# A change to a kernel

A Trainium2 kernel in Tile for eight cores. Each change is traced through the code before it is run; then its result is given, and at the end why.

## The inputs

From the reference program:

~~~python
D_MODEL = 1024
BATCH = 1
SEQ = 128
DEPTH = 2
DEC_BATCH = 1
DEC_SEQ = 256
PAST_LEN = 128
GRID_W = 64
HEAD_DIM = 64
D_ATT = D_MODEL // 2
D_CMLP = D_MODEL // 4
D_CONV = D_MODEL - D_ATT - D_CMLP
D_MIX = D_ATT + D_CMLP + D_CONV
H_ATT = D_ATT // HEAD_DIM
H_CMLP = D_CMLP // HEAD_DIM
CHUNK = 128
CONV_W = 3
NA_KH = 8
NA_KW = 16
NA_QB = 16
NA_KB = 32
D_IN = 3 * D_ATT + 2 * D_CMLP + 3 * D_CONV
D_FF = 2816
N_EXPERTS = 8
TOP_K = 2
N_MOD = 6
EPS = 1e-6
NEG_INF = -1e30
N_DENSE = (DEPTH + 1) // 2
N_MOE = DEPTH // 2
kernel_name = "hybrid_natten_gmlp_shortconv_dit_step"
_drawn_inputs = setup_float32
def setup_float32(seed: int = 0) -> dict:
    key = jax.random.key(0)
    ks = jax.random.split(key, 24)
    nrm = lambda k, shape, s: jax.random.normal(k, shape, jnp.float32) * s
    cache_shape = (DEC_BATCH, DEPTH, PAST_LEN, H_ATT, HEAD_DIM)
    return {
        'x_prompt': nrm(ks[0], (BATCH, SEQ, D_MODEL), 1.0),
        'x_sample': nrm(ks[1], (DEC_BATCH, DEC_SEQ, D_MODEL), 1.0),
        'cache_k': nrm(ks[2], cache_shape, 1.0),
        'cache_v': nrm(ks[3], cache_shape, 1.0),
        'c': nrm(ks[4], (DEC_BATCH, D_MODEL), 1.0),
        'c_ctx': nrm(ks[5], (D_MODEL,), 1.0),
        'w_ada': nrm(ks[6], (DEPTH, D_MODEL, N_MOD * D_MODEL), 0.5 * D_MODEL ** -0.5),
        'b_ada': nrm(ks[7], (DEPTH, N_MOD * D_MODEL), 0.01),
        'norm_g': 1.0 + nrm(ks[8], (DEPTH, 4, D_MODEL), 0.01),
        'w_in': nrm(ks[9], (DEPTH, D_MODEL, D_IN), D_MODEL ** -0.5),
        'w_out': nrm(ks[10], (DEPTH, D_MIX, D_MODEL), D_MIX ** -0.5),
        'rpb': nrm(ks[11], (DEPTH, H_ATT, 2 * NA_KH - 1, 2 * NA_KW - 1), 0.1),
        'g_v': 1.0 + nrm(ks[12], (DEPTH, D_CMLP), 0.01),
        'w_s': nrm(ks[13], (DEPTH, H_CMLP, CHUNK, CHUNK), CHUNK ** -0.5),
        'b_s': 1.0 + nrm(ks[14], (DEPTH, H_CMLP, CHUNK), 0.01),
        'w_conv': nrm(ks[15], (DEPTH, D_CONV, CONV_W), CONV_W ** -0.5),
        'w_ffn_gu': nrm(ks[16], (N_DENSE, D_MODEL, 2 * D_FF), D_MODEL ** -0.5),
        'w_ffn_d': nrm(ks[17], (N_DENSE, D_FF, D_MODEL), D_FF ** -0.5),
        'w_router': nrm(ks[18], (N_MOE, D_MODEL, N_EXPERTS), D_MODEL ** -0.5),
        'w_moe_gu': nrm(ks[19], (N_MOE, N_EXPERTS, D_MODEL, 2 * D_FF), D_MODEL ** -0.5),
        'w_moe_d': nrm(ks[20], (N_MOE, N_EXPERTS, D_FF, D_MODEL), D_FF ** -0.5),
    }
def setup_float32(seed=0):
    import zlib
    import numpy as np
    out = dict(_drawn_inputs(seed))
    spreads = {}
    factors = {'rpb': 200.0,
     'g_v': 141.561,
     'b_s': 200.0,
     'cache_k': 8.0,
     'cache_v': 5.527,
     'norm_g': 2.875}
    for name, (base, spread) in spreads.items():
        noise = np.random.default_rng([zlib.crc32(name.encode()), seed]).standard_normal(out[name].shape)
        drawn = base * np.exp(spread * noise) if base else spread * noise
        out[name] = __import__('jax').numpy.asarray(drawn.astype(out[name].dtype))
    for name, factor in factors.items():
        out[name] = (out[name] * factor).astype(out[name].dtype)
    return out
def setup_inputs():
    return {k: jnp.asarray(v).astype(jnp.bfloat16) for k, v in setup_float32(0).items()}
~~~

## The kernel

This version passes the check below. Parts that the changes do not touch are left out, as marked.

~~~python
import itertools
import numpy as np
import ml_dtypes
import concourse.bass as bass
from concourse import mybir
from concourse.libnrt import get_dma_mask_from_physical
from concourse.replica_groups import PhysicalAddress, logical_to_physical_core_id
BF = mybir.dt.bfloat16
F32 = mybir.dt.float32
I32 = mybir.dt.int32
ALU = mybir.AluOpType
AF = mybir.ActivationFunctionType
AX = mybir.AxisListType
GROUPS = [list(range(8))]
ALL = ("core_a", "core_b", "hbm")
PAIR = ("core_a", "core_b")
EPS = 1e-6
def input_shard_spec():
    return {
        "cache_k": (None, None, None, ALL, None),
        "cache_v": (None, None, None, ALL, None),
        "c": (None, ALL),
# ... lines 23 to 31 left out
def _window_mask():
    c = np.arange(64)
    start = np.clip(c - 8, 0, 48)
    valid = (c[None, :] >= start[:, None]) & (c[None, :] < start[:, None] + 16)
    m = np.where(valid, 0.0, -1e30).astype(np.float32)
    return np.tile(m, (2, 4)).astype(ml_dtypes.bfloat16)
def kernel(tc, ins, outs):
    nc = tc.nc
    V, S, G, T, SP = nc.vector, nc.scalar, nc.gpsimd, nc.tensor, nc.sync
    W = 384
    SYNC = mybir.DependencyInfo(mybir.DependencyClass.Sync, mybir.DependencyReason.DATA)
# ... lines 43 to 45 left out
    iota_d = nc.inline_tensor(np.tile(np.arange(1, W + 1), (128, 1)).astype(np.float16))
    tab_d = nc.inline_tensor(np.concatenate([np.eye(8), np.tile(7 - np.arange(8), (8, 1)), np.tile(np.arange(8), (8, 1))], 1).astype(np.float32))
    scr = [nc.dram_tensor(f"toep{l}", [64, 7, 128], BF) for l in range(2)]
    pid = SP.partition_id()
    with (
        tc.manual_schedule(),
        tc.sbuf_pool(name="keep", bufs=1) as keep,
        tc.sbuf_pool(name="ring", bufs=18) as ring,
        tc.sbuf_pool(name="tmp", bufs=2) as tmp,
        tc.psum_pool(name="ps", bufs=8) as psum_main,
    ):
        psp = [psum_main]
        def ps(shape, dt=F32):
            n = int(np.prod(shape[1:]))
            full = psp[0].tile([128, 512 if dt == F32 else 1024], dt, name="ps", tag="ps")
            v = full[: shape[0], :n]
            if len(shape) == 3:
                v = v.rearrange("p (a b) -> p a b", a=shape[1])
            elif len(shape) == 4:
                v = v.rearrange("p (a b c) -> p a b c", a=shape[1], b=shape[2])
            return v
        def kt(shape, dt, name, tag=None):
            return keep.tile(shape, dt, name=name, tag=tag or name)
# ... lines 69 to 96 left out
        def table(func):
            S.activation(dmy[:, 1:2], dmy[:, 0:1], func)
# ... lines 99 to 102 left out
        def load_ada(l, j):
            t = ring.tile([128, 2048], BF, name="w", tag="w")
            d = SP.dma_start(out=t[:], in_=ins["w_ada"][l, :, j * 2048:(j + 1) * 2048])
            wada[l, j] = t
            return d
# ... lines 108 to 113 left out
        stg1 = kt([96, 128], BF, "stg1", tag="stg1")
        xr = kt([128, 3, 1024], BF, "xr", tag="b0")
        SP.dma_start(out=xr[:, 0, :], in_=ins["x_prompt"][0])
        for t in range(2):
# ... lines 118 to 125 left out
        def after(dma, send):
            tc.add_manual_dep(dma.ins, send, SYNC, reason="keep the DMA engines free for the exchange")
        def load_win(l, dep, mid=lambda: None):
            t = tmp.tile([128, 8, 352], BF, name="win", tag="win", bufs=1)
# ... lines 130 to 140 left out
        def load_wout(l, dep=None, js=(0, 1, 2, 3)):
            ts = []
            w = ins["w_out"]
            for j in js:
                t = ring.tile([128, 2, 1024], BF, name="w", tag="w")
                d = SP.dma_start(out=t[0:64], in_=w[l, 128 * j:128 * j + 128, :].rearrange("(r p) n -> p r n", p=64))
                if j == js[0] and dep:
                    after(d, dep)
                SP.dma_start(out=t[64:96], in_=w[l, 512 + 64 * j:512 + 64 * j + 64, :].rearrange("(r p) n -> p r n", p=32))
                SP.dma_start(out=t[96:128], in_=w[l, 768 + 64 * j:768 + 64 * j + 64, :].rearrange("(r p) n -> p r n", p=32))
                ts.append(t)
            return ts
# ... lines 153 to 155 left out
        NF = (12, 10)
        def moe_tile(j):
            if j < 2:
                return am1w[:, j]
            if j == 12:
                return kt([128, 2, 1024], BF, "wx", tag="fs")
            if j == 13:
                return hall[:].rearrange("p a b c -> p (a b c)")[:, 0:2048].rearrange("p (k c) -> p k c", k=2)
            if j == 14:
                ahead.append(ring.tile([128, 8, 256], BF, name="w", tag="w"))
            if j == 18:
                return ahead[0]
            return ring.tile([128, 8, 256] if is_up(j) else [128, 2, 1024], BF, name="w", tag="w")
        def is_up(j):
            return j < 12 or 18 <= j < 28
# ... lines 171 to 190 left out
        def w_up(e, f):
            b, h = e * 18 + f // 2 * 2, (f % 2) * 128
            return moe_w[b][:, :, h:h + 128], moe_w[b + 1][:, :, h:h + 128]
        def w_down(e, f):
            return moe_w[e * 18 + NF[e] + f // 2][:, f % 2, :]
# ... lines 196 to 212 left out
        def load_toep(l, eng=SP):
            for h in range(2):
                for t in range(2):
                    src = bass.AP(scr[l], (3 - 2 * t - h) * 128 + 63, [[7 * 128 - 1, 64], [128, 4], [1, 64]])
                    eng.dma_start(out=toep2[h * 64:h * 64 + 64, l, t, :].rearrange("p (a b) -> p a b", a=4), in_=src)
        def mask_toep(l):
            G.tensor_tensor(toep2[:, l], toep2[:, l], mask[:].unsqueeze(1).broadcast_to([128, 2, 256]), ALU.add)
        def load_params_a():
            for l in range(2):
                SP.dma_start(out=scr[l][:, :, :], in_=pad[:, l])
            SP.dma_start(out=ckr[:], in_=ins["cache_k"][0, :, :, 0, :].rearrange("l t d -> t l d"))
            SP.dma_start(out=mask[:], in_=mask_d[:, :])
        def load_params_b():
            load_toep(0)
            load_ada(0, 1)
            SP.dma_start(out=wcv[:], in_=ins["w_conv"][:, :, :].rearrange("l c j -> c l j"))
            SP.dma_start(out=wsr[:], in_=ins["w_s"][:, 0].rearrange("l p q -> p l q"))
            SP.dma_start(out=gvb2[:], in_=ins["g_v"][:, :].unsqueeze(0).broadcast_to([128, 2, 32]))
            load_ada(0, 2)
            SP.dma_start(out=cv2[:], in_=ins["cache_v"][0, :, :, 0, :].rearrange("l t d -> t l d"))
            for l in range(2):
                SP.dma_start(out=bsr2[:, l, :].rearrange("p (c q) -> p c q", c=3), in_=ins["b_s"][l, 0:1, :].unsqueeze(1).broadcast_to([1, 3, 128]))
            SP.dma_start(out=xo[0:16, :], in_=ins["x_prompt"][0, bass.ds(pid * 16, 16), :])
            SP.dma_start(out=xo[16:48, :], in_=ins["x_sample"][0, bass.ds(pid * 32, 32), :])
        def load_moe_params():
            SP.dma_start(out=tri[:], in_=tri_d[:, :])
            SP.dma_start(out=iot[:], in_=iota_d[:, :])
            SP.dma_start(out=own[:], in_=tab_d[bass.ds(pid, 1), :].broadcast_to([128, 24]))
            SP.dma_start(out=wrr[:], in_=ins["w_router"][0].rearrange("(k p) e -> p k e", p=128))
        def warm(n):
            p = ps([128, 512])
            for _ in range(n):
                T.matmul(p, lhsT=ones, rhs=wide[:], start=True, stop=True)
        with tc.collective(replica_groups=GROUPS, shared_outs=[b[:] for b in shared], sems=8) as cc:
            semi = itertools.cycle(range(8))
            def send(dst, src, pat, kind="repeat"):
                sem = cc.sems[next(semi)]
                inc = cc.remote_dma_broadcast_einops(dst, src, remote_sem=sem, **{kind: pat})
                cc.wait_inc(sem, inc, acquire=[dst])
                return cc.last_trigger.ins.name
# ... lines 253 to 257 left out
            def ada_part(l, j, msend, off):
                p = ps([128, 16, 4])
                w = wada[l, j]
                for n in range(16):
                    T.matmul(p[:, n, :], lhsT=w[:, n * 128:(n + 1) * 128], rhs=chl[:], start=True, stop=True)
                return V.tensor_reduce(msend[:, off:off + 32].rearrange("p (n s) -> p n s", s=2),
                                p.rearrange("p n (h s) -> p n s h", h=2), AX.X, ALU.add)
            def ada_sum(l, i0, i1, recv):
                n = (i1 - i0) * 16
                mv = mod[l][:, i0:i1].rearrange("p i d s -> p (i d s)")
                V.tensor_reduce(mv, recv[:].rearrange("p r f -> p f r"), AX.X, ALU.add)
                bv = bT[:, l * 48 + i0 * 8:l * 48 + i1 * 8]
                V.tensor_tensor(mod[l][:, i0:i1].rearrange("p i d s -> p (i d) s"),
                                mod[l][:, i0:i1].rearrange("p i d s -> p (i d) s"),
                                bv.unsqueeze(2).broadcast_to([128, n // 2, 2]), ALU.add)
# ... lines 273 to 277 left out
            ss = kt([128, 3], F32, "ss")
            xn = kt([128, 3, 1024], BF, "xn", tag="b1")
            S.activation(xn[:, 0, :], xr[:, 0, :], AF.Square, accum_out=ss[:, 0:1])
            V.scalar_tensor_tensor(xn[:, 1, :], xr[:, 1, :], 1.0, xr[:, 1, :], ALU.mult, ALU.mult, accum_out=ss[:, 1:2])
# ... lines 282 to 294 left out
            def root_recip(out, mean, scale=1.0):
                S.activation(out, mean, AF.Abs_reciprocal_sqrt, bias=epst[:mean.shape[0]], scale=scale)
            def rsqrt_mean(out, in_, scale, n):
                t = tmp.tile([128, 3], F32, name="rsm", tag="rsm")
                V.tensor_scalar(t[:in_.shape[0], :n], in_, scale, EPS, ALU.mult, ALU.add)
                G.tensor_tensor(out, t[:in_.shape[0], :n], mhalf[:in_.shape[0], :n], ALU.pow)
# ... lines 301 to 305 left out
            def gb(l, f):
                return gT[:, l, f, :].unsqueeze(2).broadcast_to([128, 8, 2])
# ... lines 308 to 315 left out
            for k in range(8):
                for t in range(3):
                    for i in range(2):
                        T.matmul(pxn[k][:, t * 128:(t + 1) * 128], lhsT=xr[:, t, k * 128:(k + 1) * 128], rhs=dx[:, t, i, :], start=i == 0, stop=i == 1)
            hT0 = kt([128, 8, 384], BF, "hT0", tag="b2")
            for k in range(8):
                p = pxn[k]
# ... lines 323 to 335 left out
            def trans_k(l):
                p = ps([64, 128], BF)
                T.transpose(p, ckr[:, l, :], ident[:])
                V.tensor_copy(kcT[l][:], p)
            def trans_w(l):
                p = ps([128, 128], BF)
                T.transpose(p, wsr[:, l, :], ident[:])
                V.tensor_copy(wsT[l][:], p)
            def conv_diag(l):
                for j in range(3):
                    V.tensor_scalar(dw[l][:, j, :], ident[0:32, 0:32], wcf[:, l, j:j + 1], None, ALU.mult)
            def mix_params(l):
                V.scalar_tensor_tensor(Af[l][:], mod[l][:, 4], 1.0, gb(l, 2), ALU.add, ALU.mult)
                V.tensor_tensor(Gm[l][:], mod[l][:, 2], gb(l, 1), ALU.mult)
                V.tensor_tensor(Gf[l][:], mod[l][:, 5], gb(l, 3), ALU.mult)
            def split(fn):
                for s, a, b in ((0, 0, 16), (1, 16, 48)):
                    last = fn(s, slice(a, b))
                return last
            def mulvec(out, in_, vec):
                split(lambda s, c: V.tensor_tensor(out[:, :, c], in_[:, :, c], vec[:, :, s:s + 1].broadcast_to([128, 8, c.stop - c.start]), ALU.mult))
            def sum_sq(src):
                sq = tmp.tile([128, 8, 48], BF, name="sq", tag="sq", bufs=1)
                S.activation(sq[:], src, AF.Square)
                return sq
            def rms_col(sq):
                pc = ps([48, 1])
                for k in range(8):
                    T.matmul(pc, lhsT=sq[:, k, :], rhs=onem[:, 0:1], start=k == 0, stop=k == 7)
                r = tmp.tile([48, 1], F32, name="rr", tag="rr")
                root_recip(r[:], pc)
                return r
            def rms_wide(sq):
                pr = ps([128, 48])
                for k in range(8):
                    T.matmul(pr, lhsT=onem[:], rhs=sq[:, k, :], start=k == 0, stop=k == 7)
                r = tmp.tile([128, 48], F32, name="rw", tag="rw")
                S.activation(r[:], pr, AF.Abs_reciprocal_sqrt, bias=epst[:])
                return lambda n=8: r[:].unsqueeze(1).broadcast_to([128, n, 48])
            def gated(out, sq, pieces, vec, done=lambda k0, k1: None):
                prev = None
                for emit, k0, k1 in pieces:
                    y = emit(k0, k1)
                    if prev:
                        done(*prev)
                    prev = k0, k1
                    S.activation(sq[:, k0:k1], y, AF.Square)
                    split(lambda s, c: V.tensor_tensor(out[:, k0:k1, c], y[:, :, c],
                                                       vec[:, k0:k1, s:s + 1].broadcast_to([128, k1 - k0, c.stop - c.start]), ALU.mult))
                done(*prev)
            def residual(pieces, Gvec):
                sq = tmp.tile([128, 8, 48], BF, name="sq", tag="sq", bufs=1)
                yg = tmp.tile([128, 8, 48], F32, name="e0", tag="e0")
                gated(yg, sq, pieces, Gvec)
                warm(1)
                r = rms_wide(sq)
                warm(4)
                V.tensor_tensor(yg[:], yg[:], r(), ALU.mult)
                V.tensor_tensor(xT[:], xT[:], yg[:], ALU.add)
            def spread(dst, vec):
                for s_, a, b in ((0, 0, 16), (1, 16, 48)):
                    G.tensor_copy(dst[:, :, a:b], vec[:, :, s_:s_ + 1].broadcast_to([128, 8, b - a]))
            def prenorm(Avec, shx, out, nwarm):
                sq = sum_sq(xT[:])
                warm(1)
                xa = tmp.tile([128, 8, 48], F32, name="e0", tag="e0")
# ... lines 402 to 410 left out
            def blk(ap, off, n):
                return ap[:, off:off + n].rearrange("p (r t) -> p r t", r=8)
            nat = ((0, 16, 0, 128, 1), (16, 48, 128, 256, 131))
            def mixer(l, h, win, wo, hooks):
# ... lines 415 to 425 left out
                    def add(k0, k1):
                        for k in range(k0, k1):
                            for p, (c0, m) in zip(outp, groups):
                                for s, o, n in regs:
                                    T.matmul(p[:, o:o + n], lhsT=win[:, k, c0:c0 + m], rhs=h(k, s), start=False, stop=k == 7 and s == 1)
# ... lines 431 to 439 left out
                vmT = tmp.tile([32, 384], F32, name="vmT", tag="vmT", bufs=1)
                V.tensor_copy(vmT[:], pV[64:96])
                uG = tmp.tile([32, 384], F32, name="uG", tag="uG", bufs=1)
# ... lines 443 to 456 left out
                kT = tmp.tile([64, 384], BF, name="kT", tag="kT", bufs=1)
                qT = tmp.tile([64, 384], BF, name="qT", tag="qT", bufs=1)
                gvm = tmp.tile([128, 3, 32], F32, name="gvm", tag="gvm")
                sqv = tmp.tile([128, 3, 32], F32, name="sqv", tag="sqv")
# ... lines 461 to 466 left out
                vT = tmp.tile([64, 384], BF, name="vT", tag="vT", bufs=1)
# ... lines 468 to 488 left out
                vr = tmp.tile([128, 3, 64], BF, name="vr", tag="vr", bufs=1)
# ... lines 490 to 492 left out
                cgs = tmp.tile([32, 384], F32, name="cgs", tag="cgs", bufs=1)
# ... lines 494 to 496 left out
                rv = tmp.tile([128, 3], F32, name="rv", tag="rv")
                gvg = tmp.tile([128, 3, 32], F32, name="gvg", tag="gvg")
                for i, (pS, nk, vals, off) in enumerate(jobs):
                    nm.append(tmp.tile([128, 1], F32, name="nm", tag=f"nm{i}"))
                    V.tensor_reduce(nm[i][:], pS, AX.X, ALU.max, negate=True)
                    P.append(tmp.tile([128, nk * 128], BF, name="P", tag=f"P{i}", bufs=1))
                    sm.append(tmp.tile([128, 1], F32, name="sm", tag=f"sm{i}"))
                    rs.append(tmp.tile([128, 1], F32, name="rs", tag=f"rs{i}"))
                    dg.append(tmp.tile([128, 128], BF, name="dg", tag=f"dg{i}", bufs=1))
                    PT.append(tmp.tile([128, nk, 128], BF, name="PT", tag=f"PT{i}", bufs=1))
                    S.activation(P[i][:], pS, AF.Exp, bias=nm[i][:], accum_out=sm[i][:])
                    if i == 0:
                        st = tmp.tile([128, 3], F32, name="st", tag="st")
# ... lines 510 to 512 left out
                vmf = tmp.tile([128, 3, 32], F32, name="vmf", tag="vmf")
                vmh = tmp.tile([128, 3, 32], BF, name="vmh", tag="vmh")
                vml = tmp.tile([128, 3, 32], BF, name="vml", tag="vml")
                rvb = rv[:].unsqueeze(2).broadcast_to([128, 3, 32])
                G.tensor_tensor(vmf[:], gvg[:], rvb, ALU.mult)
                def norm(i):
                    V.reciprocal(rs[i][:], sm[i][:])
                    V.tensor_scalar(dg[i][:], ident[:], rs[i][:], None, ALU.mult)
                pPs = {}
                def p_t(i):
                    nk = jobs[i][1]
                    pPs[i] = ps([128, nk, 128])
                    for j in range(nk):
                        T.matmul(pPs[i][:, j, :], lhsT=P[i][:, j * 128:(j + 1) * 128], rhs=dg[i][:], start=True, stop=True)
                def p_v(i):
                    pS, nk, vals, off = jobs[i]
                    for j in range(nk):
                        T.matmul(pO[:, off:off + 128], lhsT=vals[j], rhs=PT[i][:, j, :], start=j == 0, stop=j == nk - 1)
# ... lines 531 to 549 left out
                bgs = tmp.tile([32, 384], F32, name="bgs", tag="bgs", bufs=1)
# ... lines 551 to 560 left out
                oT = tmp.tile([128, 8, 48], BF, name="oT", tag="oT", bufs=1)
# ... lines 562 to 578 left out
                def w_out(k0, k1):
                    p = ps([128, k1 - k0, 48])
                    for n in range(k0, k1):
                        for r in range(8):
                            T.matmul(p[:, n - k0, :], lhsT=wo[r // 2][:, r % 2, n * 128:(n + 1) * 128], rhs=orecv[:, r, :], start=r == 0, stop=r == 7)
                    return p
# ... lines 585 to 587 left out
            def send_f(n, fs):
                a, b = {3: (0, 4), 6: (4, 7), 7: (7, 8)}[n]
                return send(frecv[:].rearrange("p r (k t) -> p r k t", k=8)[:, :, a:b, :], fs[:, :, a:b, :], "R p S k t -> S p R k t", "rearrange")
            def reduce_f(k0, k1):
                p = ps([128, k1 - k0, 48])
                if k1 == 7:
                    warm(3)
                for a, b in ((0, 4), (4, 7), (7, 8)):
                    if k0 <= a < k1:
                        for r in range(8):
                            T.matmul(p[:, a - k0:b - k0, :], lhsT=ident[:], rhs=frecv[:, r, a * 48:b * 48].rearrange("p (k t) -> p k t", t=48), start=r == 0, stop=r == 7)
                return p
            f_pieces = [(reduce_f, 0, 4), (reduce_f, 4, 8)]
            wts = {}
            def l0_ssr(e):
                wts["wo0"] = load_wout(0, e)
                wo0.extend(wts["wo0"])
            def l0_o(e):
# ... lines 606 to 609 left out
                for j in range(4):
                    t = ring.tile([128, 2, 704], BF, name="w", tag="w")
# ... lines 612 to 618 left out
                t = ring.tile([128, 2, 1024], BF, name="w", tag="w")
                (SP.dma_start(out=t[:], in_=ins["w_ffn_d"][0, 0:256, :].rearrange("(k p) n -> p k n", p=128)))
                wfd.append(t)
                t = ring.tile([128, 2, 1024], BF, name="w", tag="w")
# ... lines 623 to 654 left out
            aT = tmp.tile([128, 3, 384], BF, name="aTf", tag="aTf", bufs=1)
# ... lines 656 to 665 left out
                V.tensor_tensor(aT[:m, f, :], g[:m], pu[:m].rearrange("p a b -> p (a b)"), ALU.mult)
            table(AF.Abs_reciprocal_sqrt)
            for j in range(3):
                ada_part(1, j, m2s, 32 * j)
            send(m2r[:], m2s[:], "R p f -> S p R f")
            for n in range(8):
                p = ps([128, 8, 48])
                for f in range(3):
                    m = 128 if f < 2 else 96
                    T.matmul(p, lhsT=wfd[f // 2][:m, f % 2, n * 128:(n + 1) * 128], rhs=aT[:m, f, :], start=f == 0, stop=f == 2)
                e = (V.tensor_copy if n % 2 else S.copy)(fs[:, :, n, :], p).ins.name
                if n in (3, 6, 7):
                    send_f(n, fs)
            wo1.extend(load_wout(1, e, (2, 3)))
            load_moe(4)
            ada_sum(1, 0, 6, m2r)
            V.scalar_tensor_tensor(Am[1][:], mod[1][:, 1], 1.0, gb(1, 0), ALU.add, ALU.mult)
            mix_params(1)
            mask_toep(1)
            shb = kt([128, 8, 48], F32, "shb")
            ctab = kt([48, 8], F32, "ctab")
            V.tensor_copy(wrf[:], wrr[:])
            shx1 = kt([128, 8, 48], F32, "shx1", tag="shx")
            spread(shx1, mod[1][:, 0])
            spread(shb, mod[1][:, 3])
            warm(9)
            residual(f_pieces, Gf[0])
            hs1 = kt([128, 8, 48], BF, "hs1")
            e = prenorm(Am[1], shx1, hs1, 8)
            table(AF.Gelu_apprx_tanh)
            p = ps([48, 8])
            for k in range(8):
                T.matmul(p, lhsT=shb[:, k, :], rhs=wrf[:, k, :], start=k == 0, stop=k == 7)
            V.tensor_copy(ctab[:], p)
            load_moe(7, e)
            def l1_ssr(e):
                load_moe(7, e)
            def l1_o(e):
                load_moe(11, e)
            mixer(1, lambda k, s: hall[:, :, k, 16:48] if s else hall[:, :, k, 0:16], win1, wo1, {"ssr": l1_ssr, "o": l1_o})
            pus = [ps([128, 512]) for i in range(3)]
            gts = [kt([128, W], F32, f"gm{i}", tag=f"gt{i}") for i in range(3)]
            for i in range(3):
                G.memset(gts[i][:], 0.0)
                S.copy(pus[i][:, 0:W], gts[i][:])
            xa = tmp.tile([128, 8, 48], F32, name="e0", tag="e0")
            sq = sum_sq(xT[:])
            mulvec(xa, xT, Af[1])
            pr = rms_wide(sq)
            r = rms_col(sq)
            table(AF.Exp)
            pL = ps([48, 8])
            for k in range(8):
                T.matmul(pL, lhsT=xa[:, k, :], rhs=wrf[:, k, :], start=k == 0, stop=k == 7)
            xb = tmp.tile([128, 8, 48], F32, name="e0", tag="e0")
            V.tensor_tensor(xb[:], xa[:], pr(), ALU.mult)
            hb = kt([128, 8, 48], BF, "hb")
            V.tensor_tensor(hb[:], xb[:], shb[:], ALU.add)
            xtok = kt([48, 1024], F32, "xtok")
            px = [ps([48, 512]) for _ in range(2)]
            def xtok_t(a, b):
                for k in range(a, b):
                    T.matmul(px[k // 4][:, k % 4 * 128:k % 4 * 128 + 128], lhsT=xT[:, k, :], rhs=identF[:], start=True, stop=True)
            xtok_t(0, 2)
            lg = tmp.tile([48, 8], F32, name="lg", tag="lg")
            V.scalar_tensor_tensor(lg[:], pL, r[:], ctab[:], ALU.mult, ALU.add)
            top = tmp.tile([48, 8], F32, name="top", tag="top")
            V.max(top[:], lg[:])
            nm1 = tmp.tile([48, 1], F32, name="nm1", tag="nm1")
            V.tensor_scalar(nm1[:], top[:, 0:1], -1.0, None, ALU.mult)
            ex = tmp.tile([48, 8], F32, name="ex", tag="ex")
            S.activation(ex[:], lg[:], AF.Exp, bias=nm1[:])
            rsend = kt([48, 1024], BF, "rsend", tag="rsend")
            gsend = kt([48, 8, 9], BF, "gsend")
            pt = [ps([48, 512], BF) for _ in range(2)]
            for k in range(8):
                T.transpose(pt[k // 4][:, k % 4 * 128:k % 4 * 128 + 128], hb[:, k, :], ident[:])
            S.copy(rsend[:, 0:512], pt[0])
            S.copy(rsend[:, 512:1024], pt[1])
            sel = tmp.tile([48, 8], F32, name="sel", tag="sel")
            den = tmp.tile([48, 1], F32, name="den", tag="den")
            V.scalar_tensor_tensor(sel[:], lg[:], top[:, 1:2], ex[:], ALU.is_ge, ALU.mult, accum_out=den[:])
            V.reciprocal(den[:], den[:])
            V.tensor_scalar(gsend[:, :, 0], sel[:], den[:], None, ALU.mult)
            V.tensor_scalar(gsend[:, :, 1:9], sel[:].unsqueeze(1).broadcast_to([48, 8, 8]), den[:], None, ALU.mult)
            table(AF.Silu)
            xtok_t(2, 8)
            warm(3)
            for h in range(2):
                S.copy(xtok[:, h * 512:h * 512 + 512], px[h])
            sem = cc.sems[next(semi)]
            inc = 0
            for b in range(3):
                inc += cc.remote_dma_broadcast_einops(grecv[:, b, :], gsend[16 * b:16 * b + 16], remote_sem=sem, rearrange="R p S f -> S (R p) f")
            cc.wait_inc(sem, inc, acquire=[grecv[:]])
            sem = cc.sems[next(semi)]
            inc = 0
            for b in range(3):
                inc += cc.remote_dma_broadcast_einops(rows[:, b, :], rsend[16 * b:16 * b + 16, :], remote_sem=sem, repeat="R p f -> S (R p) f")
                if b == 0:
                    first = cc.last_trigger.ins.name
            cc.wait_inc(sem, inc, acquire=[rows[:]])
            load_moe(36 - moe_h[0], first)
            m01 = kt([128, 3, 9], BF, "m01")
            V.tensor_scalar(m01[:], grecv[:], 0.0, None, ALU.is_gt)
            pP = ps([128, 4, 9])
            for b in range(3):
                T.matmul(pP[:, 3, :], lhsT=ones, rhs=m01[:, b, :], start=b == 0, stop=b == 2)
            for b in range(3):
                for c in range(b):
                    T.matmul(pP[:, b, :], lhsT=ones, rhs=m01[:, c, :], start=c == 0, stop=False)
                T.matmul(pP[:, b, :], lhsT=tri[:], rhs=m01[:, b, :], start=b == 0, stop=True)
            warm(4)
            cnt = kt([1, 3], I32, "cnt")
            cf = kt([1, 4], F32, "cf")
            V.tensor_scalar(cnt[:, 0:1], pP[0:1, 3, 0:1], 1.0, None, ALU.max)
            q1 = kt([128, 3, 9], F32, "q1")
            V.scalar_tensor_tensor(q1[:], pP[:, 0:3, :], 1.0, m01[:], ALU.add, ALU.mult)
            oneh = kt([128, 2, 3, W], BF, "oneh", tag="b1")
            def width(x):
                for eng in (T, S, V):
                    n = eng.value_load(cnt[0:1, x:x + 1])
                    eng.move_shape([eng.shape_register(x)], [[(1, n), (0, 1), (0, 1), (0, 1)]])
            for r in range(3):
                V.tensor_scalar(oneh[:, 0, r, :], iot[:], q1[:, r, 0:1], None, ALU.is_equal)
            width(0)
            cn = kt([128, 9], F32, "cn")
            V.tensor_copy(cn[:], pP[:, 3, :])
            key = kt([128, 8], F32, "key")
            V.scalar_tensor_tensor(key[:], cn[:, 1:9], 8.0, own[:, 8:16], ALU.mult, ALU.add)
            gt8 = kt([128, 8, 8], F32, "gt8")
            V.tensor_tensor(gt8[:], key[:].unsqueeze(1).broadcast_to([128, 8, 8]), key[:].unsqueeze(2).broadcast_to([128, 8, 8]), ALU.is_gt)
            rank = kt([128, 8], F32, "rank")
            V.tensor_reduce(rank[:], gt8[:], AX.X, ALU.add)
            rc = kt([128, 1], F32, "rc")
            V.scalar_tensor_tensor(key[:], rank[:], 1.0, own[:, 0:8], ALU.mult, ALU.mult, accum_out=rc[:])
            ph = kt([128, 8], F32, "ph")
            V.tensor_scalar(ph[:], rank[:], rc[:], 7.0, ALU.add, ALU.is_equal)
            V.scalar_tensor_tensor(key[0:1, :], ph[0:1, :], 1.0, own[0:1, 16:24], ALU.mult, ALU.mult, accum_out=cf[:, 3:4])
            V.tensor_copy(cnt[:, 2:3], cf[:, 3:4])
            V.scalar_tensor_tensor(key[0:1, :], ph[0:1, :], 1.0, cn[0:1, 1:9], ALU.mult, ALU.mult, accum_out=cf[:, 1:2])
            V.tensor_scalar(cnt[:, 1:2], cf[:, 1:2], 1.0, None, ALU.max)
            ex_id.append(SP.value_load(cnt[0:1, 2:3]))
            load_moe(30)
            phb = ph[:].unsqueeze(1).broadcast_to([128, 3, 8])
            pick = kt([128, 3, 8], F32, "pick")
            qe = kt([128, 3], F32, "qe")
            def slots_e1():
                V.tensor_tensor(pick[:], q1[:, :, 1:9], phb, ALU.mult)
                V.tensor_reduce(qe[:], pick[:], AX.X, ALU.add)
                for r in range(3):
                    V.tensor_scalar(oneh[:, 1, r, :], iot[:], qe[:, r:r + 1], None, ALU.is_equal)
            def dy(eng, ap, reg):
                return ap.shape_from_register(eng.shape_register(reg))
            def copy_dy(i, out, in_, reg):
                if i % 2:
                    return V.tensor_copy(dy(V, out, reg), dy(V, in_, reg))
                else:
                    return S.activation(dy(S, out, reg), dy(S, in_, reg), AF.Copy)
            warm(1)
            he = [kt([128, 8, W], BF, f"he{e}", tag=("b0", "b2")[e]) for e in range(2)]
            def gather(e, k):
                p = ps([128, W])
                for r in range(3):
                    T.matmul(dy(T, p, e), lhsT=rows[:, r, k * 128:(k + 1) * 128], rhs=dy(T, oneh[:, e, r, :], e), start=r == 0, stop=r == 2)
                copy_dy(k if e else 0, he[e][:, k, :], p, e)
            for k in range(8):
                gather(0, k)
            wid = kt([1, 5], I32, "wid")
            cfs = kt([1, 2, 2], F32, "cfs")
            def late_widths():
                V.tensor_copy(cf[:, 0:1], cn[0:1, 0:1])
                V.tensor_reduce(cf[:, 2:3], cf[:, 0:2], AX.X, ALU.max)
                G.tensor_scalar(wid[:, 0:2], cf[:, 0:2], 128.0, 127.0, ALU.is_gt, ALU.mult)
                G.tensor_scalar(wid[:, 2:3], cf[:, 2:3], 256.0, 127.0, ALU.is_gt, ALU.mult)
                G.tensor_scalar(wid[:, 0:3], wid[:, 0:3], 1.0, None, ALU.add)
                for x in range(2):
                    G.tensor_scalar(cfs[:, x], cf[:, 0:2], 128.0 + 128 * x, 128.0, ALU.is_gt, ALU.mult)
                G.tensor_tensor(cfs[:, 0], cfs[:, 0], cfs[:, 1], ALU.add)
                G.tensor_scalar(wid[:, 3:5], cfs[:, 0], 128.0, None, ALU.add)
            ohT = tmp.tile([128, 2, 3, 384], BF, name="ohT", tag="win", bufs=1)
            gf = kt([128, 2, 3], F32, "gf")
            def gate_map(e):
                if e == 0:
                    V.tensor_copy(gf[:, 0], grecv[:, :, 0])
                    V.tensor_tensor(pick[:], grecv[:, :, 1:9], phb, ALU.mult)
                    V.tensor_reduce(gf[:, 1], pick[:], AX.X, ALU.add)
                for r in range(3):
                    G.tensor_scalar(oneh[:, e, r, :], oneh[:, e, r, :], gf[:, e, r:r + 1], None, ALU.mult)
            def slot_map(e, c):
                p = ps([128, 384])
                for r in range(3):
                    rg = 4 if c == 2 else 2 + e
                    a, b = p[:, r * 128:(r + 1) * 128], ident[:]
                    T.matmul(dy(T, a, rg) if c else a, lhsT=oneh[:, e, r, c * 128:(c + 1) * 128], rhs=dy(T, b, rg) if c else b, start=True, stop=True)
                if c:
                    rg = 7 if c == 2 else 5 + e
                    S.activation(dy(S, ohT[:, e, c, :], rg), dy(S, p, rg), AF.Copy)
                else:
                    S.activation(ohT[:, e, c, :], p, AF.Copy)
            am = [kt([128, NF[e], W], BF, f"am_{e}", tag=f"am{e}") for e in range(2)]
            for e in range(2):
                for f in range(NF[e]):
                    wg, wu = w_up(e, f)
                    i = e * 12 + f
                    pg = ps([128, W])
                    pu = pus[i % 3][:, 0:W]
                    g = gts[i % 3]
                    for k in range(8):
                        T.matmul(dy(T, pg, e), lhsT=wg[:, k, :], rhs=dy(T, he[e][:, k, :], e), start=k == 0, stop=k == 7)
                    for k in range(8):
                        T.matmul(dy(T, pu, e), lhsT=wu[:, k, :], rhs=dy(T, he[e][:, k, :], e), start=k == 0, stop=k == 7)
                    S.activation(dy(S, g[:], e), dy(S, pg, e), AF.Silu)
                    V.tensor_tensor(am[e][:, f, :], g[:], pu, ALU.mult)
                    if i == 1:
                        slots_e1()
                        late_widths()
                    if i == 3:
                        width(1)
                    if 4 <= i < 12:
                        gather(1, i - 4)
                    if i in (5, 12):
                        gate_map(i // 12)
                    if 13 <= i < 16 or 18 <= i < 21:
                        slot_map(i // 18, (i - 13) % 5)
                    if i in (9, 10, 11):
                        c = i - 9
                        for eng in (T, S):
                            n = eng.value_load(wid[0:1, c:c + 1])
                            eng.move_shape([eng.shape_register(2 + c), eng.shape_register(5 + c)],
                                           [[(1, n), (0, 1), (0, 1), (0, 1)], [(1, n), (128, 3), (0, 1), (0, 1)]])
                    if i in (12, 14):
                        c = (i - 12) // 2
                        n = S.value_load(wid[0:1, 3 + c:4 + c])
                        S.move_shape([S.shape_register(8 + c)], [[(1, n), (0, 1), (0, 1), (0, 1)]])
            table(AF.Abs_reciprocal_sqrt)
            fT = [kt([128, 8, W], BF, "fT0", tag="b0"), tmp.tile([128, 3, W], BF, name="fT1", tag="aTf", bufs=1)]
            fs2 = kt([128, 8, 8, 48], BF, "fs2", tag="fs")
            fr = [kt([128, 8, 384], BF, "fr0", tag="b1"), kt([128, 3, 384], BF, "fr1", tag="b2")]
            G.memset(fT[0][:], 0.0)
            G.memset(fT[1][:], 0.0)
            G.memset(fr[0][:], 0.0)
            G.memset(fr[1][:], 0.0)
            def down(e, n):
                p = ps([128, W])
                for f in range(NF[e]):
                    T.matmul(dy(T, p, e), lhsT=w_down(e, f)[:, n * 128:(n + 1) * 128], rhs=dy(T, am[e][:, f, :], e), start=f == 0, stop=f == NF[e] - 1)
                return copy_dy(1 if e else n, fT[e][:, n % 3 if e else n, :], p, e).ins.name
            def to_slots(e, n):
                m = n % 3 if e else n
                p = ps([128, 384])
                T.matmul(p[:, 0:128], lhsT=fT[e][:, m, 0:128], rhs=ident[:], start=True, stop=True)
                for c in (1, 2):
                    T.matmul(dy(T, p[:, c * 128:c * 128 + 128], 2 + e if c == 1 else 4), lhsT=fT[e][:, m, c * 128:c * 128 + 128],
                             rhs=dy(T, ident[:], 2 + e if c == 1 else 4), start=True, stop=True)
                S.activation(dy(S, fr[e][:, m, :], 8 + e), dy(S, p, 8 + e), AF.Copy)
            def to_tokens(n):
                p = ps([128, 384])
                m = (n, n % 3)
                for e in range(2):
                    T.matmul(p, lhsT=fr[e][:, m[e], 0:128], rhs=ohT[:, e, 0, :], start=e == 0, stop=False)
                for c in (1, 2):
                    for e in range(2):
                        rg = 5 + e if c == 1 else 7
                        T.matmul(dy(T, p, rg), lhsT=fr[e][:, m[e], c * 128:c * 128 + 128], rhs=dy(T, ohT[:, e, c, :], rg), start=False, stop=c == 2 and e == 1)
                S.activation(fs2[:, :, n, :].rearrange("p s (b t) -> p s b t", b=3), p.rearrange("p (b s t) -> p s b t", b=3, s=8), AF.Copy)
                if n in (3, 6, 7):
                    send_f(n, fs2)
            for n in range(8):
                e = down(0, n)
                if n == 4:
                    send(kvr[:], kvs[:].rearrange("p l f -> p (l f)"), "R p f -> S p R f")
                    after(cc.last_trigger, e)
                    for l in range(2):
                        SP.dma_start(out=outs[2][0, l].rearrange("t h d -> t h d"), in_=kvr[:, :, l * 128:l * 128 + 64])
                        SP.dma_start(out=outs[3][0, l].rearrange("t h d -> t h d"), in_=kvr[:, :, l * 128 + 64:l * 128 + 128])
                if n:
                    to_slots(0, n - 1)
            to_slots(0, 7)
            for n in range(8):
                down(1, n)
                if n:
                    to_slots(1, n - 1)
                if n > 1:
                    to_tokens(n - 2)
            to_slots(1, 7)
            to_tokens(6)
            to_tokens(7)
            warm(1)
            sq = tmp.tile([128, 8, 48], BF, name="sq", tag="sq", bufs=1)
            yb = kt([128, 8, 48], BF, "yb", tag="hb")
            pt = [ps([48, 512], BF) for _ in range(2)]
            pc = ps([48, 1])
            r = tmp.tile([48, 1], F32, name="rr", tag="rr")
            def y_rows(k0, k1):
                for k in range(k0, k1):
                    T.matmul(pc, lhsT=sq[:, k, :], rhs=onem[:, 0:1], start=k == 0, stop=k == 7)
                if k1 == 8:
                    root_recip(r[:], pc)
                for k in range(k0, k1):
                    T.transpose(pt[k // 4][:, k % 4 * 128:k % 4 * 128 + 128], yb[:, k, :], ident[:])
            gated(yb, sq, [(reduce_f, 0, 4), (reduce_f, 4, 7), (reduce_f, 7, 8)], Gf[1], y_rows)
            halves = [slice(0, 512), slice(512, 1024)]
            osend = [kt([48, 512], BF, f"osend{h}", tag=("rsend", "b1")[h])[:] for h in range(2)]
            for h, c in enumerate(halves):
                V.scalar_tensor_tensor(osend[h], pt[h], r[:], xtok[:, c], ALU.mult, ALU.add)
            landed = [cc.sems[next(semi)] for _ in range(2)]
            for arm in tc.SwitchCoreId([mybir.EngineType.Pool, mybir.EngineType.SP], n=128):
                rank = arm.logical % 8
                home = [logical_to_physical_core_id(arm.logical - rank + q, arm.node_id_4) for q in range(8)]
                to = PhysicalAddress.from_phys(home[0])
                mask = [get_dma_mask_from_physical(q, home[0]) for q in home]
                for h, c in enumerate(halves):
                    cc.remote_dma_fused([bass.RemoteDMATransfer(dma_engine_mask=mask[rank], pieces=[
                        (
                            [bass.Src(osend[h][a:z, :])],
                            [bass.Dst(d, rid=to.rid, pnc=to.pnc, write_sem=landed[h].sem)],
                        )
                        for d, a, z in ((rows[16 * rank:16 * rank + 16, 0, c], 0, 16), (rows[rank % 4 * 32:rank % 4 * 32 + 32, 1 + rank // 4, c], 16, 48))
                    ])])
                if rank == 0:
                    for h, c in enumerate(halves):
                        cc.wait_inc(landed[h], sum(m.bit_count() for m in mask), acquire=[rows[:, :, c]])
                        SP.dma_start(out=outs[0][0][:, c], in_=rows[:, 0, c])
                        for b in range(2):
                            SP.dma_start(out=outs[1][0][128 * b:128 * b + 128, c], in_=rows[:, b + 1, c])
~~~

## The check

Each version is built for the chip and then run in the instruction-level simulator with its race detector on. The run must end, and the outputs must be finite and agree with the reference within bounds. A version can fail by a data race, a semaphore race, a deadlock, NaN or inf, wrong values, a read of memory that it has not written, or a refusal by the build. The simulator fills memory that was never written with NaN and refuses most reads of bytes that still belong to an earlier tile. Tile gives a tile its slot at its first write; tiles of one tag take their slots in the order in which the code first writes them, while other ready work may be reordered; a deadlock over slots is found when the kernel is built. The race detector takes semaphore waits and drains, with what follows from them, as order. Queue order serves between TensorE's matmuls and transposes, except in the row-tile case below; on another engine it does not order a compute instruction's write after an earlier compute instruction's read, whatever the distance. It also counts as data races, when nothing orders them, two engines on one PSUM bank and 32-partition quadrant, reads included; two matmuls from different row tiles of one tiling mode into one bank and quadrant; and two Pool instructions in which different Q7 cores both read or both write the same 16 partitions, the cores being counted from each operand's start partition. A wait on an engine's compute instruction covers its earlier compute instructions. Most reads of SBUF or PSUM bytes last written under another tensor's name are refused, padding included.

## Change 1, to the kernel above

~~~diff
--- before.py
+++ after.py
@@ -863,6 +863,8 @@
                     S.activation(dy(S, ohT[:, e, c, :], rg), dy(S, p, rg), AF.Copy)
                 else:
                     S.activation(ohT[:, e, c, :], p, AF.Copy)
+            fT1 = tmp.tile([128, 3, W], BF, name="fT1", tag="aTf", bufs=1)
+            fr0 = kt([128, 8, 384], BF, "fr0", tag="b1")
             am = [kt([128, NF[e], W], BF, f"am_{e}", tag=f"am{e}") for e in range(2)]
             for e in range(2):
                 for f in range(NF[e]):
@@ -894,17 +896,18 @@
                             n = eng.value_load(wid[0:1, c:c + 1])
                             eng.move_shape([eng.shape_register(2 + c), eng.shape_register(5 + c)],
                                            [[(1, n), (0, 1), (0, 1), (0, 1)], [(1, n), (128, 3), (0, 1), (0, 1)]])
+                    if i == 14:
+                        G.memset(fT1[:], 0.0)
+                        G.memset(fr0[:], 0.0)
                     if i in (12, 14):
                         c = (i - 12) // 2
                         n = S.value_load(wid[0:1, 3 + c:4 + c])
                         S.move_shape([S.shape_register(8 + c)], [[(1, n), (0, 1), (0, 1), (0, 1)]])
             table(AF.Abs_reciprocal_sqrt)
-            fT = [kt([128, 8, W], BF, "fT0", tag="b0"), tmp.tile([128, 3, W], BF, name="fT1", tag="aTf", bufs=1)]
+            fT = [kt([128, 8, W], BF, "fT0", tag="b0"), fT1]
             fs2 = kt([128, 8, 8, 48], BF, "fs2", tag="fs")
-            fr = [kt([128, 8, 384], BF, "fr0", tag="b1"), kt([128, 3, 384], BF, "fr1", tag="b2")]
+            fr = [fr0, kt([128, 3, 384], BF, "fr1", tag="b2")]
             G.memset(fT[0][:], 0.0)
-            G.memset(fT[1][:], 0.0)
-            G.memset(fr[0][:], 0.0)
             G.memset(fr[1][:], 0.0)
             def down(e, n):
                 p = ps([128, W])
~~~

### Trace

1. The diff, in order.
   - Hunk 1 creates `fT1` (pool `tmp`, tag `aTf`, one buffer, [128, 3, 384] bf16) and `fr0` (pool `keep`, tag `b1`, one buffer, [128, 8, 384] bf16) before the up-projection loop.
   - Hunk 2a adds, at `i == 14`, `G.memset(fT1[:], 0.0)` and `G.memset(fr0[:], 0.0)`.
   - Hunk 2b makes the lists `fT` and `fr` use these tiles.
   - Hunk 2c drops the two memsets after the loop. `fT0` and `fr1` keep theirs.
   - No PSUM bank, semaphore or shape register is touched.

2. Space. `fT1` is 3·384·2 = 2304 bytes and `fr0` is 6144 bytes per partition, with the same shapes and tags as before. The slots do not grow.

3. The `aTf` slot. Its earlier tile is `aT`, last read by layer 0's `T.matmul(p, lhsT=wfd[...], rhs=aT[:m, f, :], ...)`, far before the loop. The memset at `i == 14` waits for those reads. The next writer is `down(1, 0)` through `copy_dy`, after the loop. Nothing printed uses this slot in between.

4. The `b1` slot. The earlier tile is `oneh` (2·3·384·2 = 4608 bytes). Its uses by trip:
   - i = 1: `slots_e1` writes half 1.
   - i = 4..11: `gather(1, 0..7)` reads it on TensorE.
   - i = 5 and 12: `gate_map(0)` and `gate_map(1)` scale it on Pool.
   - i = 13, 14, 15: `slot_map(0, 0..2)` reads it.
   - i = 18, 19, 20: `slot_map(1, 0..2)` reads it.

   So the memset of `fr0` stands in the code before four of the trips' reads of `oneh` are complete: i = 15, 18, 19, 20. Are zeros read there?

5. `fr0` gets its slot at its first write, and that slot is free only when every accessor of `oneh` is done, the later-written ones included. The memset is therefore held until the matmuls of i = 20 finish, and those trips still read `oneh` data.

6. Does holding it close a cycle? Pool's queue around that point is `gate_map(1)` (three tensor_scalars, i = 12), memset `fT1`, memset `fr0`, then memsets `fT0` and `fr1` after the loop. The trips up to i = 20 need from Pool:
   - the `gate_map` results, ahead of the memset;
   - `wid` from `late_widths` at i = 1, also ahead;
   - the initial `gts` memsets, far ahead.

   TensorE at i = 15..20 further needs `he[1]`, PSUM slots drained by ScalarE and VectorE, and weights loaded by SP. None of these waits on `fr0`. ScalarE's writes to `ohT` and VectorE's `tensor_tensor` into `am` touch neither new tile. The graph is acyclic: PE(i = 20) to memset `fr0` to `to_slots(0, 0)`.

7. Can the builder place a first write ahead, in code, of the old tile's last readers? The printed code already demands this of the ring. `load_moe(30)` precedes the loop, and nothing in the loop loads. `moe_tile` puts j = 2..11, 14..17 and the ahead tile in the ring, 15 tiles. `NF` of (12, 10) gives expert 1 tiles 18..32, of which 19..32 are 14 more. That is 29 over `bufs=18`, so at least 11 loads must take slots of tiles whose reads are written later, inside the loops. The body of `load_moe` is left out, but `w_up` and `w_down` index `moe_w` with no load between. The same kind of forward release serves `fr0`.

8. Order for the race detector. `gate_map` reads and writes `oneh` on Pool and the memset overwrites those bytes on Pool; queue order does not cover a write after a read. `slot_map(1, c)` for r = 0..2 waits for the `gate_map(1)` instructions, and the memset waits for TensorE through i = 20. A wait on a `gate_map(1)` instruction covers Pool's earlier ones. The chain closes it. VectorE's writes of `oneh` precede the gathers that read them. Both memsets start at partition 0 over 128 partitions, so each Q7 core keeps its own 16; the Trainium skill's GPSIMD page gives core k partitions 16k to 16k+15.

9. Are the zeros intact at use? `down(1, n)` writes a register width of `fT1`, and `to_slots(1, n)` reads whole 128-column blocks; the tail is still zero or an older finite value. `fr0` is first written by `to_slots(0, 0)` with register 8, after the memset, by a tracked dependency. All 6144 bytes are covered by the memset, so no byte stays under an old name.

10. First-write order of `b1` remains `xn`, `oneh`, `fr0`, `osend1` among printed tiles. In `keep`, `b0` and `b2` are unchanged. SBUF memset to bf16 on Pool was already in use and stays legal.

11. Pool work after the held memset: `fT0`, whose `he0` readers end at i = 11, and `fr1`, whose `he1` readers end at i = 21. The kv `send` comes at n = 4 of the down loop. All are needed only after the loop, so the hold harms nothing.

12. Weighing. The riskiest access is `G.memset(fr0[:], 0.0)` at i = 14 over `oneh`'s slot. It is closed by the release that waits for `lhsT=oneh[:, e, r, c * 128:(c + 1) * 128]` of i = 20, which needs nothing behind that memset. The residual risk is a builder that refuses the forward release. The forecast is a pass.

Verdict before the run: it passes the check (chance of passing: 85 in 100).

### Result

The version passed the check.

## Why change 1 passed

A near version deadlocked:

~~~text
concourse.bass_interp.DeadlockException: Deadlock detected!
Tile fr0_1750 (needed by I-1752, InstMemset from kernel.py::869) is waiting for a slot of tag 'b1' of pool 'keep' (bufs=1); all of that tag's slots are held by oneh_1618.
Tile w_1690 (needed by I-1691, InstDMACopy from kernel.py::188) is waiting for a slot of tag 'w' (without tag= or offset=, a tile's tag is its name) of pool 'ring' (bufs=18); all of that tag's slots are held by w_1364, w_1367, w_1375, w_1376, w_1587, w_1590, w_1593, w_1657, w_1660, w_1663, w_1666, w_1669, w_1672, w_1675, w_1678, w_1681, w_1684, w_1687.
[cut]
~~~

From that version to this one:

~~~diff
--- before.py
+++ after.py
@@ -866,6 +866,4 @@
             fT1 = tmp.tile([128, 3, W], BF, name="fT1", tag="aTf", bufs=1)
             fr0 = kt([128, 8, 384], BF, "fr0", tag="b1")
-            G.memset(fT1[:], 0.0)
-            G.memset(fr0[:], 0.0)
             am = [kt([128, NF[e], W], BF, f"am_{e}", tag=f"am{e}") for e in range(2)]
             for e in range(2):
@@ -899,4 +897,7 @@
                             eng.move_shape([eng.shape_register(2 + c), eng.shape_register(5 + c)],
                                            [[(1, n), (0, 1), (0, 1), (0, 1)], [(1, n), (128, 3), (0, 1), (0, 1)]])
+                    if i == 14:
+                        G.memset(fT1[:], 0.0)
+                        G.memset(fr0[:], 0.0)
                     if i in (12, 14):
                         c = (i - 12) // 2
~~~

The kernel runs under `tc.manual_schedule()`, and the deadlock fits Pool keeping its code order there: otherwise ready work behind the memset could have gone first. `fr0` and `oneh` share tag `b1` with one buffer, so the first write `G.memset(fr0[:], 0.0)` can start only after every access of `oneh`, those written later included. It is safe if no Pool instruction behind it is needed for those accesses.

In the near version the memset stood before the loop. Behind it on Pool came `late_widths()` (i = 1) and `gate_map` (i = 5 and 12), which itself rewrites `oneh`. The memset waited for `oneh`, and `oneh` for Pool work behind the memset. The message names the first half of this: `fr0_1750` waits for tag `b1`, held by `oneh_1618`. The second half follows from the order of the Pool instructions in the code. The second line, `w_1690` waiting for a ring slot, is likely a consequence: TensorE's `value_load(wid[0:1, c:c + 1])` at i = 9 lacks `wid`, so weight tiles are not released.

With `if i == 14:` both `gate_map` calls and all of `late_widths` are ahead of the memset. The reads of `oneh` still to come, in `slot_map` at i = 15, 18, 19 and 20, are TensorE matmuls that need no later Pool result. The rule comes from the message and the stated slot rule; the instruction order comes from the code.

On a chip. No chip run of this version is shown, and a pass in the simulator leaves that open.

The trace in hindsight. The forecast was right. Step 6 decided it, with step 5: it listed the Pool results the trips up to i = 20 need, `gate_map` and `wid`, and found them ahead of the memset. That is exactly the order the near version lacked. Step 7 leaned on the left-out body of `load_moe` for its precedent of forward slot releases; the result settles its doubt, and step 12's, whether the builder accepts a first write placed before the old tile's last readers.

To carry over. When a memset that first writes a one-buffer tag is moved earlier under a manual schedule, list the old tile's remaining accesses in code order and check that none of them is, or needs, an instruction behind the memset on the same engine.
